# A change to a kernel

A Trainium2 kernel in Tile. Each change is traced through the code before it is run; then its result is given, and at the end why.

## The inputs

From the reference program:

~~~python
D_MODEL = 1024
BATCH = 1
SEQ = 512
DEPTH = 2
GRID_W = 64
HEAD_DIM = 64
Q_BLOCK = 128
ROPE_THETA = 10000.0
EPS = 1e-6
A_HEADS = 8
A_KV_HEADS = 2
B_HEADS = 8
B_Q_RANK = 384
B_KV_RANK = 256
B_NOPE = 64
B_ROPE = 32
B_V = 64
C_HEADS = 16
C_WIN_ROWS = 8
C_WIN_COLS = 16
D_FF = 4 * D_MODEL
A_Q = A_HEADS * HEAD_DIM
A_KV = A_KV_HEADS * HEAD_DIM
EVEN_SPLITS = (A_Q, A_Q + A_KV, A_Q + 2 * A_KV, A_Q + 2 * A_KV + B_Q_RANK,
               A_Q + 2 * A_KV + B_Q_RANK + B_KV_RANK)
EVEN_IN = A_Q + 2 * A_KV + B_Q_RANK + B_KV_RANK + B_ROPE
MIX_WIDTH = A_HEADS * HEAD_DIM + B_HEADS * B_V
C_WIDTH = C_HEADS * HEAD_DIM
N_EVEN = (DEPTH + 1) // 2
N_ODD = DEPTH // 2
kernel_name = "hybrid_gqa_mla_natten_encoder"
_drawn_inputs = setup_inputs
def setup_inputs(seed: int = 0) -> dict:
    key = jax.random.key(seed)
    ks = jax.random.split(key, 20)
    def w(k, shape, fan_in):
        return jax.random.normal(k, shape, jnp.float32) * (fan_in ** -0.5)
    def gain(k, shape):
        return 1.0 + 0.05 * jax.random.normal(k, shape, jnp.float32)
    return {
        "x": jax.random.normal(ks[0], (BATCH, SEQ, D_MODEL), jnp.float32),
        "norm_mix": gain(ks[1], (DEPTH, D_MODEL)),
        "ev_w_in": w(ks[2], (N_EVEN, D_MODEL, EVEN_IN), D_MODEL),
        "ev_a_q_norm": gain(ks[3], (N_EVEN, HEAD_DIM)),
        "ev_a_k_norm": gain(ks[4], (N_EVEN, HEAD_DIM)),
        "ev_b_q_norm": gain(ks[5], (N_EVEN, B_Q_RANK)),
        "ev_b_w_uq": w(ks[6], (N_EVEN, B_Q_RANK, B_HEADS * (B_NOPE + B_ROPE)), B_Q_RANK),
        "ev_b_kv_norm": gain(ks[7], (N_EVEN, B_KV_RANK)),
        "ev_b_w_ukv": w(ks[8], (N_EVEN, B_KV_RANK, B_HEADS * (B_NOPE + B_V)), B_KV_RANK),
        "ev_w_out": w(ks[9], (N_EVEN, MIX_WIDTH, D_MODEL), MIX_WIDTH),
        "od_w_qkv": w(ks[10], (N_ODD, D_MODEL, 3 * C_WIDTH), D_MODEL),
        "od_rpb": 0.1 * jax.random.normal(ks[11], (N_ODD, C_HEADS, 2 * C_WIN_ROWS - 1, 2 * C_WIN_COLS - 1), jnp.float32),
        "od_w_out": w(ks[12], (N_ODD, C_WIDTH, D_MODEL), C_WIDTH),
        "norm_ffn": gain(ks[13], (DEPTH, D_MODEL)),
        "ffn_w_up": w(ks[14], (DEPTH, D_MODEL, D_FF), D_MODEL),
        "ffn_w_down": w(ks[15], (DEPTH, D_FF, D_MODEL), D_FF),
        "final_norm": gain(ks[16], (D_MODEL,)),
    }
def setup_inputs(seed=0):
    import zlib
    import numpy as np
    out = dict(_drawn_inputs(seed))
    spreads = {}
    factors = {'norm_mix': 3.628,
     'ev_a_q_norm': 8.0,
     'ev_a_k_norm': 8.0,
     'ev_b_q_norm': 8.0,
     'ev_b_kv_norm': 8.0,
     'od_rpb': 7.032}
    for name, (base, spread) in spreads.items():
        noise = np.random.default_rng([zlib.crc32(name.encode()), seed]).standard_normal(out[name].shape)
        drawn = base * np.exp(spread * noise) if base else spread * noise
        out[name] = __import__('jax').numpy.asarray(drawn.astype(out[name].dtype))
    for name, factor in factors.items():
        out[name] = (out[name] * factor).astype(out[name].dtype)
    return out
~~~

## The kernel

This version passes the check below. Parts that the changes do not touch are left out, as marked.

~~~python
import math
from contextlib import ExitStack
import concourse.bass as bass
import concourse.tile as tile
from concourse import mybir
from concourse._compat import with_exitstack
F32 = mybir.dt.float32
F32R = mybir.dt.float32r
I32 = mybir.dt.int32
AF = mybir.ActivationFunctionType
ALU = mybir.AluOpType
AX = mybir.AxisListType
PSUM = bass.MemoryType.PSUM
S = 512
D = 1024
P = 128
KD = D // P
FF = 4 * D
EPS = 1e-6
NEG = -1e30
NSLOT = 30
ROWS = 8
COLS = 64
C_ID, C_I1, C_I2, C_ROPE = 0, 128, 178, 182
N_CST = C_ROPE + 4 * S
def f32(ap):
    return ap.bitcast(F32)
@with_exitstack
def encoder_kernel(ctx: ExitStack, tc: tile.TileContext, ins, out, dbg=None):
    nc = tc.nc
    PE, ACT, DVE, POOL, SP = nc.tensor, nc.scalar, nc.vector, nc.gpsimd, nc.sync
    big = ctx.enter_context(tc.tile_pool(name="big", bufs=1))
    wp = ctx.enter_context(tc.tile_pool(name="wp", bufs=3))
    scp = ctx.enter_context(tc.tile_pool(name="scp", bufs=6))
    pp = ctx.enter_context(tc.tile_pool(name="pp", bufs=5))
    tp = ctx.enter_context(tc.tile_pool(name="tp", bufs=6))
    ps = ctx.enter_context(tc.tile_pool(name="ps", bufs=1, space=PSUM))
    dr = ctx.enter_context(tc.tile_pool(name="dr", bufs=1, space=bass.MemoryType.DRAM))
    free = list(range(NSLOT))
    def take(n=1):
        assert len(free) >= n, "out of slots"
        got = [free.pop(0) for _ in range(n)]
        return got
    def give(*slots):
        free.extend(slots)
    cnt = [0]
    def nm(s):
        cnt[0] += 1
        return f"{s}_{cnt[0]}"
    class Slot:
        def __init__(self, dt=F32R):
            self.i = take()[0]
            self.t = big.tile([P, 1024], dt, tag=f"a{self.i}", name=nm("a"))
        def pair(self):
            return self.t.rearrange("p (a b) -> p a b", a=2)
        def free(self):
            give(self.i)
    def bank(tag, bufs):
        return ps.tile([P, 512], F32, tag=tag, bufs=bufs, name=nm(tag))
    def mmb():
        return bank("mm", 3)
    def sbk():
        return bank("s", 2)
    def stb():
        return bank("t", 2)
    def ob():
        return bank("o", 1)
    def scratch(dt=F32):
        return scp.tile([P, 512], dt, tag="sc", name=nm("sc"))
    def tiny(n, dt=F32):
        return tp.tile([P, n], dt, tag=f"ti{n}", name=nm("ti"))
    def keep(shape, dt, name):
        return big.tile(shape, dt, tag=name, name=name)
# ... lines 74 to 86 left out
    w_in = ins["ev_w_in"][0]
    def load_x(q, z=None):
        a, m = (0, 256) if z is None else (128 * z, 128)
        SP.dma_start(xq[q].t.rearrange("p (j d) -> p j d", j=4)[:, :, a : a + m],
                     xv[:, :, 256 * q + a : 256 * q + a + m])
# ... lines 92 to 98 left out
    POOL.dma_start(gs.t[48:56, 0:P], ins["final_norm"].rearrange("(k p) -> k p", p=P))
    def idle_work(n, b=None):
        b = b or ob()
        for _ in range(n):
            PE.matmul(b[:, 0:P], ones, ones, start=True, stop=True)
# ... lines 104 to 109 left out
    def gmix(l, k):
        return gT[:, 8 * l + k : 8 * l + k + 1]
    def gffn(l, k):
        return gT[:, 16 + 8 * l + k : 17 + 8 * l + k]
    def gfin(k):
        return gT[:, 32 + k : 33 + k]
    def rsqrt_steps(v, n, then):
        y = tiny(n)
        yi = y.bitcast(I32)
        DVE.tensor_scalar(yi, v.bitcast(I32), 1, None, op0=ALU.logical_shift_right)
        DVE.tensor_scalar(yi, yi, -1, 0x5F3759DF, op0=ALU.mult, op1=ALU.add)
        hv = tiny(n)
        DVE.tensor_scalar(hv, v, -0.5, 1.0, op0=ALU.mult, op1=ALU.mult)
        def newton(y, left):
            a = tiny(n)
            DVE.tensor_tensor(a, y, y, op=ALU.mult)
            DVE.tensor_tensor(a, a, hv, op=ALU.mult)
            y2 = tiny(n)
            DVE.scalar_tensor_tensor(y2, a, 1.5, y, op0=ALU.add, op1=ALU.mult)
            if left:
                soon(lambda: newton(y2, left - 1))
            else:
                then(y2)
        newton(y, 2)
    def rsqrt(v, n):
        got = []
        rsqrt_steps(v, n, got.append)
        return got[0]
    def chunk(parts, nk, ncol, heads=None, eng=None, first=False):
        raw = wp.tile([P, 1024], F32, tag="raw", bufs=4, name=nm("raw"))
        r3 = raw[:, 0 : nk * ncol].rearrange("p (k n) -> p k n", k=nk)
        for lo, n, src in parts:
            dst = r3[:, :, lo : lo + n]
            if len(src.shape) == 3:
                SP.dma_start(dst, src)
            else:
                for k in range(nk):
                    SP.dma_start(dst[:, k].rearrange("p (z m) -> p z m", z=src.shape[2]), src[:, k])
        hi = wp.tile([P, 1024], F32R, tag="whi", name=nm("whi"))
        lo_ = wp.tile([P, 1024], F32R, tag="wlo", name=nm("wlo"))
# ... lines 150 to 152 left out
        def low(to, src, high):
            z = lambda: (eng or DVE).tensor_tensor(to, src, f32(high), op=ALU.subtract)
            if eng:
                z()
            else:
                lows.append(z)
        if heads is None:
            if first:
                DVE.tensor_copy(hi[:, 0:m], raw[:, 0:m])
# ... lines 162 to 173 left out
        return v(hi), v(lo_), lows
    def rows(w, k0, nk):
        return w[k0 * P : (k0 + nk) * P, :].rearrange("(k p) n -> p k n", p=P)
    asked, ready, low_parts = [], [], []
    AHEAD = 2
    def plan(*spec, make=None):
        asked.append((make or chunk, spec))
        return len(asked) - 1
    def weights(i, ahead=AHEAD):
        while len(ready) < min(i + ahead + 1, len(asked)):
            make, spec = asked[len(ready)]
            hi, lo, lows = make(*spec)
            ready.append((hi, lo))
            low_parts.append(lows)
            give_low(len(ready) - fixed[0])
        give_low(i + 1)
        return ready[i]
    fixed = [0]
    given = [0]
    def give_low(n):
        while given[0] < n:
            for z in low_parts[given[0]]:
                z()
            given[0] += 1
    off_d, off_a = [], []
    def soon(z, later=None):
        if fixed[0]:
            (off_d if later is None else later).append(z)
        else:
            z()
    def soon_a(z):
        soon(z, off_a)
    def take_up(later, n=99):
        todo = later[:n]
        del later[:n]
        for z in todo:
            z()
    def catch_up():
        take_up(off_d)
        take_up(off_a)
    def finish_off():
        while off_d or off_a:
            catch_up()
    SEVEN = [(0, 0), (2, 2), (4, 5), (3, 3), (5, 4), (6, 1), (1, 6)]
    def seven_chunk(w, k0, c0):
        raw = wp.tile([P, 1024], F32, tag="raw", bufs=4, name=nm("raw"))
        SP.dma_start(raw[:, 0:512].rearrange("p (k n) -> p k n", k=2), rows(w, k0, 2)[:, :, c0 : c0 + 256])
        r = raw.rearrange("p (b n) -> p b n", n=P)
        POOL.tensor_tensor(r[:, 6], r[:, 0], r[:, 1], op=ALU.subtract)
        POOL.tensor_tensor(r[:, 4:6], r[:, 2:3].to_broadcast([P, 2, P]), r[:, 0:7:6], op=ALU.add)
        POOL.tensor_tensor(r[:, 7], r[:, 3], r[:, 5], op=ALU.subtract)
        hi = wp.tile([P, 1024], F32R, tag="whi", name=nm("whi"))
        lo = wp.tile([P, 1024], F32R, tag="wlo", name=nm("wlo"))
        ACT.activation(hi[:, 0:896], raw[:, 128:1024], AF.Copy)
        return hi, lo, [lambda: DVE.tensor_tensor(lo[:, 0:896], raw[:, 128:1024], f32(hi[:, 0:896]),
                                                  op=ALU.subtract)]
    class Seven:
        def __init__(self, nk):
            self.slots = {}
            self.raw = {}
            self.np = nk // 2
        def number(self, kp, b):
            return 3 * kp + b if b < 3 else 3 * self.np + 4 * kp + b - 3
        def at(self, kp, b):
            q = self.number(kp, b)
            return self.slots[q // 2].t.rearrange("p (q z n) -> p q z n", q=2, z=2)[:, q % 2]
        def sums(self, kp, raw):
            t = Slot(F32)
            self.raw[kp] = raw, t
            r, t_ = (s_.t.rearrange("p (b n) -> p b n", n=256) for s_ in (raw, t))
            POOL.tensor_tensor(t_[:, 0:2], r[:, 0:1].to_broadcast([P, 2, 256]), r[:, 1:3], op=ALU.subtract)
            POOL.tensor_tensor(t_[:, 2], r[:, 2], t_[:, 0], op=ALU.subtract)
            POOL.tensor_tensor(t_[:, 3], r[:, 3], t_[:, 2], op=ALU.subtract)
        def split(self, kp):
            for b in range(7):
                i = self.number(kp, b) // 2
                if i not in self.slots:
                    self.slots[i] = Slot()
            raw, t = self.raw.pop(kp)
            r, t_ = (s_.t.rearrange("p (b n) -> p b n", n=256) for s_ in (raw, t))
            b = 0
            while b < 7:
                q = self.number(kp, b)
                n = 2 if b in (3, 5) or (b < 2 and q % 2 == 0) else 1
                s_ = r[:, 1 + b : 1 + b + n] if b < 3 else t_[:, b - 3 : b - 3 + n]
                if n == 1:
                    d = self.at(kp, b)
                    hi, lo, s_ = d[:, 0], d[:, 1], s_[:, 0]
                else:
                    q = self.number(kp, b)
                    d = self.slots[q // 2].t.rearrange("p (q z n) -> p q z n", q=2, z=2)
                    hi, lo = d[:, :, 0], d[:, :, 1]
                ACT.activation(hi, s_, AF.Copy)
                DVE.tensor_tensor(lo, s_, f32(hi), op=ALU.subtract)
                b += n
            raw.free()
            t.free()
        def free(self):
            for s_ in self.slots.values():
                s_.free()
        def plan(self, w, c0, k0=0):
            return [plan(w, k0 + 2 * kp, c0, make=seven_chunk) for kp in range(self.np)]
        def run(self, ids, evac):
            bk = group(4)
            half = lambda b, z: b[:, 256 * z : 256 * z + 256]
            dst = [(0, 0), (1, 1), (1, 0), (2, 1), (2, 0), (3, 1), (3, 0)]
            for kp in range(self.np):
                hi, lo = weights(ids[kp])
                for n, ((a, b), (i, z)) in enumerate(zip(SEVEN, dst)):
                    x = self.at(kp, b)
                    wh, wl = (y[:, P * a : P * a + P] for y in (hi, lo))
                    o = half(bk[i], z)
                    PE.matmul(o, wh, x[:, 0], start=kp == 0 and n in (0, 1, 3, 5), stop=False, skip_group_check=True)
                    PE.matmul(o, wh, x[:, 1], start=False, stop=False, skip_group_check=True)
                    PE.matmul(o, wl, x[:, 0], start=False, stop=kp == self.np - 1, skip_group_check=True)
                    yield 0.355
            w_ = Slot(F32)
            r = w_.t.rearrange("p (b n) -> p b n", n=256)
            two = lambda b: b.rearrange("p (b n) -> p b n", n=256)
            ACT.activation(r[:, 1], half(bk[0], 0), AF.Copy)
            DVE.tensor_tensor(r[:, 0:4:3], r[:, 1:2].to_broadcast([P, 2, 256]), two(bk[1]), op=ALU.add)
            DVE.tensor_tensor(r[:, 1:3], r[:, 0:1].to_broadcast([P, 2, 256]), two(bk[2]), op=ALU.add)
            DVE.tensor_tensor(r[:, 0], r[:, 1], half(bk[2], 1), op=ALU.add)
            DVE.tensor_tensor(r[:, 1:3], r[:, 1:3], two(bk[3]), op=ALU.add)
            if not evac(w_):
                w_.free()
    flip = [0]
    def group(n):
        flip[0] ^= 1
        if flip[0]:
            return [sbk(), stb(), stb(), ob()][:n]
        return [mmb(), mmb(), mmb(), sbk()][:n]
    MM3 = 0.69
    def product(w, k0, xk, cols, evac, banks=None, kstep=2, stride=None, eng=None, order=None):
        nk = len(xk)
        runs = []
# ... lines 310 to 315 left out
        offs = [sum(m for _, m in cols[:j]) for j in range(len(cols))]
        ids = []
        for kk in range(0, nk, kstep):
            n = min(kstep, nk - kk)
            if len(runs) > 1 and stride:
                src = w[(k0 + kk) * P : (k0 + kk + n) * P, :].rearrange("(k p) (z m) -> p k z m", p=P, m=stride)
                parts = [(0, ncols, src[:, :, 0 : len(runs), runs[0][1] : runs[0][1] + runs[0][2]])]
            else:
                src = rows(w, k0 + kk, n)
                parts = [(o, m, src[:, :, c : c + m]) for o, c, m in runs]
            ids.append(plan(parts, n, ncols, None, eng))
        def run():
            bk = (banks or group)(len(cols))
            def one(kk, k, j):
                hi, lo = weights(ids[kk // kstep])
                x, o, m = xk[kk + k], offs[j], cols[j][1]
                mm3(bk[j][0:m, :], hi[:, k, o : o + m], lo[:, k, o : o + m], x[:, 0, :], x[:, 1, :],
                    kk + k == 0, kk + k == nk - 1)
            for kk in range(0, nk, kstep):
                n = min(kstep, nk - kk)
                last = kk + kstep >= nk
                for a in range(len(cols) if last else n):
                    for b in range(n if last else len(cols)):
                        one(kk, *((b, order[a] if order else a) if last else (a, b)))
                        yield MM3
                    if last:
                        j = order[a] if order else a
                        evac(j, bk[j][0 : cols[j][1], :])
        return run()
    def three(n):
        return [mmb() for _ in range(n)]
    def tiles(c0, n):
        return [(c0 + o, min(P, n - o)) for o in range(0, n, P)]
    def dense(w, xk, col0, ncols, evac, k0=0):
        for _ in product(w, k0, xk, tiles(col0, ncols), evac):
            pass
    class Fill:
        def __init__(self):
            self.q, self.credit = [], 0.0
        def add(self, name, gen):
            self.q.append((name, gen))
        def step(self):
            try:
                self.credit -= next(self.q[0][1])
            except StopIteration:
                self.q.pop(0)
        def run(self, us):
            self.credit += us
            while self.q and self.credit > 0:
                self.step()
            if not self.q:
                self.credit = 0.0
        def until(self, name):
            while any(n == name for n, _ in self.q):
                self.step()
            self.credit = min(self.credit, 0.0)
    fill = Fill()
    def mm3(o, wh, wl, xh, xl, first, last):
        PE.matmul(o, wh, xh, start=first, stop=False)
        PE.matmul(o, wh, xl, start=False, stop=False)
        PE.matmul(o, wl, xh, start=False, stop=last)
    def split_g(src, g, dst):
        ACT.activation(dst[:, 0, :], src, AF.Copy, scale=g)
        soon(lambda: DVE.scalar_tensor_tensor(dst[:, 1, :], src, g, f32(dst[:, 0, :]), op0=ALU.mult,
                                              op1=ALU.subtract))
    def sumsq_acc(k, acc, eng=None):
        sq = acc if k == 0 else scratch()
        ACT.activation(sq, hT[:, k, :], AF.Square)
        if k:
            (eng or POOL).tensor_tensor(acc, acc, sq, op=ALU.add)
    def compact_r(acc):
        b = stb()
        for i in range(4):
            PE.matmul(b[:, i : i + 1], acc[:, i * P : (i + 1) * P], ones[:, 0:1], start=True, stop=True)
        v = tiny(4)
        DVE.tensor_scalar(v, b[:, 0:4], 1.0 / D, EPS, op0=ALU.mult, op1=ALU.add)
        return rsqrt(v, 4)
    def bcast_cols(col_ap, nparts, bk):
        for i in range(4):
            PE.transpose(bk[0:nparts, i * P : (i + 1) * P], col_ap(i), ident)
    X = [Slot() for _ in range(KD)]
    acc = pp.tile([P, S], F32, tag="p", name=nm("acc"))
    def make_x(k):
        b = stb()
        for j in range(4):
            o = 256 * j + P * (k % 2)
            PE.transpose(b[:, j * P : (j + 1) * P], xq[k // 2].t[:, o : o + P], ident)
        bt = b.rearrange("p (r c) -> p c r", r=ROWS)
        x3 = X[k].t.rearrange("p (a c r) -> p a c r", a=2, r=ROWS)
        g = gmix(0, k)
        ACT.activation(x3[:, 0], bt, AF.Copy, scale=g)
        DVE.scalar_tensor_tensor(x3[:, 1], bt, g, f32(x3[:, 0]), op0=ALU.mult, op1=ALU.subtract)
        DVE.tensor_copy(hT[:, k, :].rearrange("p (c r) -> p c r", r=ROWS), bt)
    XP = [s_.pair() for s_ in X]
    sw16 = [q ^ 16 for q in range(32)]
    sw8 = [q ^ 8 for q in range(32)]
    def rope(src, cos, sin, mask, n=P, far=False):
        sh = scratch()
        if far:
# ... lines 415 to 436 left out
        DVE.tensor_scalar(v, v, 1.0, EPS, op0=ALU.mult, op1=ALU.add)
# ... lines 438 to 441 left out
    QA = []
    def stat(src, idx, total, lhs, bk, n):
        sq = scratch()
        ACT.activation(sq, src, AF.Square)
        PE.matmul(bk[0:n, :], lhs, sq, start=idx == 0, stop=idx == total - 1)
    def ind1(t):
        return cst[:, C_I1 + 10 * t : C_I1 + 10 * t + 10]
    def ind2(t):
        return cst[:, C_I2 + 2 * t : C_I2 + 2 * t + 2]
    QS = [Slot(F32) for _ in range(2)]
    def ev_q(t, b):
        stat(b, t, 4, ind1(t)[:, 0:8], hold["stq"], 8)
        ACT.activation(QS[t // 2].t[:, S * (t % 2) : S * (t % 2) + S], b, AF.Copy, scale=gT[:, 45:46])
    def rope_q(t):
        QA.append(Slot())
        src = QS[t // 2].t[:, S * (t % 2) : S * (t % 2) + S]
        if t:
            hold["rope"] = rope(src, cosA, sinA, sw16, far=True)
            return
        rt = rope(src, cosA, sinA, sw16)
        q = QA[t].pair()
        for e in range(2):
            a, z = 64 * e, 64 * (1 - e)
            ACT.activation(q[a : a + 64, e, :], rt[a : a + 64, :], AF.Copy)
            DVE.tensor_tensor(q[z : z + 64, e, :], rt[a : a + 64, :], f32(q[a : a + 64, e, :]), op=ALU.subtract)
# ... lines 467 to 469 left out
        held = tc.keep_in_program_order
        held(DVE.tensor_tensor(rt, rt, sh, op=ALU.add))
# ... lines 472 to 482 left out
    KA = [Slot() for _ in range(2)]
    VA = Slot()
# ... lines 485 to 502 left out
        DVE.tensor_tensor(kn, krot, bk, op=ALU.mult)
# ... lines 504 to 509 left out
    def ev_va(b):
        vs = scratch()
        ACT.activation(vs, b, AF.Copy)
        tb = stb()
        for i in range(4):
            PE.transpose(tb[:, i * P : (i + 1) * P], vs[:, i * P : (i + 1) * P], ident)
        for i in range(4):
            src = tb[:, i * P : (i + 1) * P].rearrange("p (v e) -> p v e", v=2)
            ACT.activation(VAv[:, i, :, 0:64], src, AF.Copy, scale=r0[:, i : i + 1])
            DVE.scalar_tensor_tensor(VAv[:, i, :, 64:128], src, r0[:, i : i + 1], f32(VAv[:, i, :, 0:64]),
                                     op0=ALU.mult, op1=ALU.subtract)
    def ev_cq(t, b):
        stat2(0, t, 2, b)
        cqS.append(Slot())
        split_g(b, gT[:, 40 + t : 41 + t], cqS[t].pair())
    def ev_ckv(t, b):
        stat2(1, t, 1, b)
        ckS.append(Slot())
        split_g(b, gT[:, 43 + t : 44 + t], ckS[t].pair())
    sqs = [None, None]
    def stat2(z, t, last, b):
        if t == 0:
            sqs[z] = Slot(F32)
        sq = sqs[z].t
        if t == 0:
            ACT.activation(sq[:, 0:512], b, AF.Square)
        else:
            ACT.activation(sq[:, 512:1024], b, AF.Square)
            POOL.tensor_tensor(sq[:, 0:512], sq[:, 0:512], sq[:, 512:1024], op=ALU.add)
    def q_scales():
        rs = stats_to_tok(hold["stq"], 8, "rsQ")
        sc = keep([P, 4, 8], F32, "scA")
        DVE.tensor_scalar(sc, rs, -0.125, 1.0, op0=ALU.mult, op1=ALU.mult)
        hold["scA"] = sc
    mt0 = [512, 640, 0, 128, 256, 384]
    banks = [mmb() for _ in range(3)] + [sbk(), sbk(), ob()]
    W = {}
    def load_w(k):
        hi, lo, lows = chunk([(0, 768, rows(w_in, k, 1)[:, :, 0:768])], 1, 768, first=k == 0)
        for z in lows:
            z()
        W[k] = hi, lo
    def use_w(k, m):
        hi, lo = (z[:, 0, mt0[m] : mt0[m] + P] for z in W[k])
        mm3(banks[m], hi, lo, XP[k][:, 0, :], XP[k][:, 1, :], k == 0, k == KD - 1)
# ... lines 555 to 577 left out
    for s_ in xq:
# ... lines 579 to 600 left out
    def ev_kr(b):
        kc, kl = scratch(), scratch()
        ACT.activation(kl[0:32, :], b[32:64, :], AF.Copy)
        DVE.tensor_tensor(kc[0:32, :], b[0:32, :], kl[0:32, :], op=ALU.add)
        kr = rope(kc, cosB, sinB, sw8, 32)
        bk = stb()
        bcast_cols(lambda i: r0[:, i : i + 1].to_broadcast([P, 32]), 32, bk)
        DVE.tensor_tensor(kr[0:32, :], kr[0:32, :], bk[0:32, :], op=ALU.mult)
        kp = kst.pair()
        ACT.activation(kp[0:32, 0, :], kr[0:32, :], AF.Copy)
        DVE.tensor_tensor(kp[0:32, 1, :], kr[0:32, :], f32(kp[0:32, 0, :]), op=ALU.subtract)
# ... lines 612 to 614 left out
        raw = scratch()[:, 0 : 32 * KD].rearrange("p (k n) -> p k n", k=KD)
# ... lines 616 to 640 left out
        for s_ in X:
            s_.free()
        yield 1.5
    w_uq, w_ukv = ins["ev_b_w_uq"][0], ins["ev_b_w_ukv"][0]
    def split(src, dst, then=lambda: None):
        def low():
            DVE.tensor_tensor(dst[:, 1, :], src, f32(dst[:, 0, :]), op=ALU.subtract)
            then()
        ACT.activation(dst[:, 0, :], src, AF.Copy)
        soon(low)
    QKV = [dict(Q=[], K=[], V=[]) for _ in range(2)]
    def projB(g, last):
        Q, K, V = (QKV[g][z] for z in "QKV")
# ... lines 654 to 656 left out
        def q_part():
            CQ = [s_.pair() for s_ in cqS]
# ... lines 659 to 682 left out
        def k_part():
            CK = [s_.pair() for s_ in ckS]
# ... lines 685 to 702 left out
        def v_part():
            CK = [s_.pair() for s_ in ckS]
# ... lines 705 to 732 left out
    w_out = ins["ev_w_out"][0]
    def out_proj(w, k0, ok, cols, name):
        def ev(j, b):
            m = cols[j]
            DVE.tensor_tensor(hT[:, m, :], hT[:, m, :], b, op=ALU.add)
        gen = product(w, k0, ok, [(P * m, P) for m in cols], ev, three if name else None)
        if name:
            return name, gen
        for _ in gen:
            pass
    O = []
    def fold(o, e):
        if e == 0:
            hold["pair"] = scratch()
        a, c, pair = 64 * e, scratch(), hold["pair"]
        ACT.activation(c[0:64, :], o[64:128, :], AF.Copy)
        def add():
            DVE.tensor_tensor(pair[a : a + 64, :], o[0:64, :], c[0:64, :], op=ALU.add)
            if e:
                O.append(Slot())
                soon_a(lambda o=O[-1]: split(pair, o.pair()))
        soon(add)
    def fixed_order():
        return tc.manual_schedule(engines={mybir.EngineType.PE, mybir.EngineType.Activation, mybir.EngineType.DVE,
                                           mybir.EngineType.Pool})
    def attend(heads, step):
        late_t, late_v = [], []
        def transpose(h, i, p):
            if i % 2 == 0:
                h["pt"] = Slot(), Slot()
            h3, l3 = (s_.t.rearrange("p (k q) -> p k q", k=4)[:, :, (i % 2) * P : (i % 2 + 1) * P] for s_ in h["pt"])
            tb = stb()
            for k in range(4):
                PE.transpose(tb[:, k * P : (k + 1) * P], p[:, k * P : (k + 1) * P], ident)
            t3 = tb.rearrange("p (k q) -> p k q", k=4)
            ACT.activation(h3, t3, AF.Copy)
            DVE.tensor_tensor(l3, t3, f32(h3), op=ALU.subtract)
            if i % 2:
                late_v.append((h, i // 2, h["pt"]))
        def values(h, half, pt):
            if half == 0:
                h["o"] = ob()
            o = h["o"]
            for k in range(4):
                for n, m in enumerate(pt):
                    PE.matmul(o[:, 256 * half : 256 * half + 256], h["vlhs"](k), m.t[:, 256 * k : 256 * k + 256],
                              start=k == 0 and n == 0, stop=k == 3 and n == 1, skip_group_check=True)
            for s_ in pt:
                s_.free()
            if half:
                fold(o, h["e"])
                h["after"]()
        def scores(h, i):
# ... lines 786 to 791 left out
            p = pp.tile([P, 512], F32, tag="p", name=nm("p"))
# ... lines 793 to 819 left out
            def done(i, t=t, e=e):
                if e == 1 and t < 3 and i == 0:
                    sum_q(t + 1)
                if i == 3 and e:
                    QA[t].free()
                    if t % 2:
                        KA[t // 2].free()
# ... lines 827 to 829 left out
    def heads_B(g):
        fill.until(f"v{g}")
        Q, K, V = (QKV[g][z] for z in "QKV")
        vv = [s_.t.rearrange("p (i h e) -> p i h e", i=2, h=4) for s_ in V]
        for j in range(4):
            q, k = Q[j].pair(), K[j].pair()
            def passes(i, q=q, k=k):
                ts = slice(i * P, (i + 1) * P)
                return [(q[0:96, 0, ts], k[0:96, 0, :]), (q[0:96, 1, ts], k[0:96, 0, :]),
                        (q[0:96, 0, ts], k[0:96, 1, :])]
            def done(i, j=j):
                if i == 3:
                    Q[j].free()
                    K[j].free()
            def after(j=j):
                if j == 3:
                    for s_ in V:
                        s_.free()
            yield dict(e=j % 2, done=done, after=after, scale=lambda i: hold["scB"][:, i : i + 1], passes=passes,
                       vlhs=lambda kt, j=j: vv[kt // 2][:, kt % 2, j, :])
    rate = {"A": 1.5, 0: 1.5, 1: 0.75}
    def all_heads():
        yield from heads_A()
        yield from heads_B(0)
        yield from heads_B(1)
    count = [0]
    def step(h, i):
        n = count[0]
        count[0] += 1
        if n == 35:
            ok = [s_.pair() for s_ in O]
            assert len(ok) == 4
            fill.add(*out_proj(w_out, 0, ok, [0, 1, 2], "out"))
            projB(1, True)
            fill.add(*out_proj(w_out, 0, ok, [3, 4, 5], "out"))
            fill.add(*out_proj(w_out, 0, ok, [6, 7], "out"))
        fill.run(1.5)
# ... lines 867 to 869 left out
    fill.add("z", latents())
    projB(0, False)
    attend(all_heads(), step)
    fill.until("out")
    ok = [s_.pair() for s_ in O[4:]]
    flip[0] = 1
    for c in range(2):
        out_proj(w_out, 4, ok, [4 * c + j for j in range(4)], None)
    for s_ in O:
        s_.free()
    O.clear()
    SIZES = (6, 8, 6, 12), (6, 10, 8, 8)
    def first_product(l):
        w = ins["ffn_w_up"][l]
        X = [Slot() for _ in range(KD)]
        acc = pp.tile([P, S], F32, tag="p", name=nm("acc"))
# ... lines 886 to 889 left out
        U, R = [], []
        rb = keep([P, S], F32, "rb")
        state = dict(c=SIZES[l][0], ids=None, plain=False)
        x7 = Seven(KD)
        def ev(j, b):
            U.append(Slot())
            t = scratch()
            DVE.scalar_tensor_tensor(t, b, 0.0, rb, op0=ALU.max, op1=ALU.mult)
            uu = scratch()
            ACT.activation(uu, t, AF.Square)
            split(uu, U[-1].pair())
        def norm():
            r = compact_r(acc)
            bk = stb()
            bcast_cols(lambda i: r[:, i : i + 1].to_broadcast([P, P]), P, bk)
            ACT.activation(rb, bk, AF.Copy)
        def x_sums(kp):
            raw = Slot(F32)
            for z in range(2):
                k = 2 * kp + z
                DVE.scalar_tensor_tensor(raw.t[:, S * z : S * z + S], hT[:, k, :], gffn(l, k), rb, op0=ALU.mult,
                                         op1=ALU.mult)
            x7.sums(kp, raw)
        def raw_evac(w_):
            ACT.activation(w_.t, w_.t, AF.Relu)
            ACT.activation(w_.t, w_.t, AF.Square)
            R.append(w_)
            return True
        def pair_evac(w_):
            raw_evac(w_)
            R.pop()
            for z in range(2):
                U.append(Slot())
                split(w_.t[:, S * z : S * z + S], U[-1].pair())
        def plain():
            four = product(w, 0, xp, tiles(0, 512), ev, lambda n: [mmb(), mmb(), mmb(), sbk()])
            two = product(w, 0, xp, tiles(512, 256), ev, lambda n: [sbk(), ob()], kstep=4)
            for n, _ in enumerate(four):
                if n == (11 if l == 0 else 13):
                    norm()
                if n == 14:
                    x_sums(0)
                    x_sums(1)
            for n, _ in enumerate(two):
                if n == 4:
                    x_sums(2)
                if n == 6:
                    x_sums(3)
            flip[0] = 1
            for s_ in X:
                s_.free()
            state["plain"] = True
        def later(c, n):
            if (c, n) in ((0, 2), (0, 10), (0, 18), (1, 4)):
                x7.split({(0, 2): 0, (0, 10): 1, (0, 18): 2, (1, 4): 3}[c, n])
        def ahead():
            state["ids"] = x7.plan(w, P * state["c"])
        def stage(n, raw=0):
            if not state["plain"]:
                plain()
            left = n + raw - len(U)
            while left:
                i = state["ids"]
                state["c"] += 2
                left -= 2
                if left:
                    ahead()
                for _ in x7.run(i, pair_evac if left >= raw else raw_evac):
                    pass
            if state["c"] == 32:
                x7.free()
            got = list(U), list(R)
            U.clear()
            R.clear()
            return got
        return stage, ahead, later
    def mlp(l):
        stage, ahead, later = first_product(l)
        w = ins["ffn_w_down"][l]
        k0 = 0
        for z, n in enumerate(SIZES[l][:3]):
            raw = SIZES[l][3] if z == 2 else 0
            U, R = stage(n, raw)
            up = [s_.pair() for s_ in U]
            def ev(m, b):
                DVE.tensor_tensor(hT[:, m, :], hT[:, m, :], b, op=ALU.add)
            gens = [product(w, k0, up, tiles(512 * c, 512), lambda j, b, c=c: ev(4 * c + j, b)) for c in range(2)]
            k0 += n
            if raw:
                u7 = Seven(raw)
                ids = [u7.plan(w, 256 * m, k0) for m in range(4)]
                u7.sums(0, R[0])
            else:
                ahead()
            every = 8 * n // u7.np if raw else 0
            for c, gen in enumerate(gens):
                for i, _ in enumerate(gen):
                    if z == 0:
                        later(c, i)
                    if raw:
                        kp, at = divmod(4 * n * c + i, every)
                        if at == 0 and kp + 1 < u7.np:
                            u7.sums(kp + 1, R[kp + 1])
                        if at == 2 and kp < u7.np:
                            u7.split(kp)
            for s_ in U:
                s_.free()
        for m in range(4):
            def evac(w_):
                h2 = hT[:, 2 * m : 2 * m + 2, :]
                DVE.tensor_tensor(h2, h2, w_.t.rearrange("p (z n) -> p z n", z=2), op=ALU.add)
            for _ in u7.run(ids[m], evac):
                pass
        u7.free()
    mlp(0)
    bx = dr.tile([16, 2, P, 256], F32, name="bx")
    R = Slot(F32)
    Fi = Slot(F32)
    Fe = Slot(F32)
    rpb = ins["od_rpb"][0]
    for qr in range(8):
        SP.dma_start(R.t[16 * qr : 16 * qr + 16, 0:248],
                       rpb.rearrange("h a b -> h (a b)")[:, (7 - qr) * 31 : (7 - qr) * 31 + 248])
    POOL.memset(Fi.t[:, 0:376], NEG)
    POOL.memset(Fe.t[:, 256:512], NEG)
    rv = R.t[:, 0:248].rearrange("p (k d) -> p d k", d=31)
    POOL.tensor_copy(Fi.t[:, 0:376].rearrange("p (j k) -> p j k", k=8)[:, 15:31, :], rv[:, 7:23, :])
    POOL.tensor_copy(Fe.t[:, 0:248].rearrange("p (j k) -> p j k", k=8), rv)
    bxv = bx.rearrange("h t (c r) k -> t c r h k", r=8)
    for c in range(16):
        SP.dma_start(bxv[0, c].rearrange("r h k -> r h k"), Fi.t[:, (15 - c) * 8 : (15 - c) * 8 + 256])
        v, off = (1, (7 - c) * 8) if c < 8 else (0, (23 - c) * 8)
        SP.dma_start(bxv[1, c][:, :, 128 * v : 128 * v + 128], Fe.t[:, off : off + 128])
        SP.dma_start(bxv[1, c][:, :, 128 - 128 * v : 256 - 128 * v], Fe.t[:, 256:384])
    R.free()
    Fi.free()
    Fe.free()
    X = [Slot() for _ in range(KD)]
    acc = pp.tile([P, S], F32, tag="p", name=nm("acc"))
    for k in range(KD):
        split_g(hT[:, k, :], gmix(1, k), X[k].pair())
    XP = [s_.pair() for s_ in X]
    w_qkv = ins["od_w_qkv"][0]
    def rows_r1():
        r1 = keep([P, 4], F32, "r1")
        DVE.tensor_copy(r1, compact_r(acc))
        bk = stb()
        bcast_cols(lambda i: r1[:, i : i + 1].to_broadcast([P, P]), P, bk)
        rb = keep([P, S], F32, "rb")
        ACT.activation(rb, bk, AF.Copy)
        hold["r1"], hold["rb"] = r1, rb
    PC = [{} for _ in range(8)]
    def projC(t):
        def ev(j, b):
            d = PC[t]
            n_ = scratch()
            if j == 0:
# ... lines 1047 to 1049 left out
                def up():
                    SP.dma_start(f32(ka[64:128, :, :]), f32(ka[0:64, :, :]))
                def down():
                    for z in range(2):
                        POOL.dma_start(f32(kb[64 * z : 64 * z + 64, :, :]), f32(ka[64:128, :, :]))
                    soon(up)
                soon_a(lambda: split(n_, ka, down))
            else:
# ... lines 1058 to 1063 left out
                def high():
                    ACT.activation(q[:, 0, :], n_, AF.Copy)
                    soon(low)
                def low():
                    DVE.tensor_tensor(lo, n_, f32(q[:, 0, :]), op=ALU.subtract)
                    POOL.dma_start(f32(q[0:64, 1, :]), f32(q[64:128, 0, :]))
                    POOL.dma_start(f32(q[64:128, 1, :]), f32(lo[64:128, :]))
                    soon(last)
                def last():
                    SP.dma_start(f32(q[64:128, 0, :]), f32(lo[0:64, :]))
                soon_a(high)
        return product(w_qkv, 0, XP, [(D * z + P * t, P) for z in range(2)], lambda j, b: ev(1 - j, b),
                       lambda n: [mmb() for _ in range(n)], kstep=4, stride=D, order=(1, 0))
    VC = {}
    def valuesC(g, banks):
        ids = [plan([(0, 256, rows(w_qkv, kk, 4)[:, :, 2 * D + 256 * g : 2 * D + 256 * g + 256])], 4, 256)
               for kk in (0, 4)]
        def run():
            bk = banks()
            VC[g] = []
            def one(c, k, i):
                hi, lo = (w[:, k, :] for w in weights(ids[c]))
                o = bk[i // 2][:, 256 * (i % 2) : 256 * (i % 2) + 256]
                x = XP[4 * c + k][:, :, i * P : (i + 1) * P]
                first = c == 0 and k == 0 and i % 2 == 0
                PE.matmul(o, x[:, 0], hi, start=first, stop=False, skip_group_check=True)
                PE.matmul(o, x[:, 0], lo, start=False, stop=False, skip_group_check=True)
                PE.matmul(o, x[:, 1], hi, start=False, stop=c == 1 and k == 3, skip_group_check=True)
            for k in range(4):
                for i in range(4):
                    one(0, k, i)
                    yield 0.355
            for i in range(4):
                for k in range(4):
                    one(1, k, i)
                    yield 0.355
                if i % 2:
                    VC[g].append(Slot())
                    v = VC[g][-1].t.rearrange("p (i h e) -> p i h e", i=2, h=4)
                    for ii in range(2):
                        src = bk[i // 2][:, 256 * ii : 256 * ii + 256].rearrange("p (h e) -> p h e", h=4)
                        r = hold["r1"][:, i - 1 + ii : i + ii]
                        ACT.activation(v[:, ii, :, 0:64], src, AF.Copy, scale=r)
                        soon(lambda v=v, ii=ii, src=src, r=r: DVE.scalar_tensor_tensor(
                            v[:, ii, :, 64:128], src, r, f32(v[:, ii, :, 0:64]), op0=ALU.mult, op1=ALU.subtract))
        return run()
    def attend_C(step):
        late = [None]
        def unit(h, u, s, first):
            d, e = h["d"], h["e"]
            q, k = d["Q"].pair(), d["K"][e].pair()
            if u < 3:
                lh = q[:, e, 128 + 128 * u : 256 + 128 * u]
                rh = [k[:, z, 128 * u : 128 * u + 256] for z in range(2)]
            else:
                lh = q[:, e, 0:128]
                rh = [k[:, z, :].rearrange("p (a b) -> p a b", b=128)[:, 0:4:3, :] for z in range(2)]
            for n in range(2):
                PE.matmul(s, lh, rh[n], start=first and n == 0, stop=n == 1, skip_group_check=True)
        def norm(p, tt):
            DVE.reciprocal(tt[:, 2:3], tt[:, 1:2])
            POOL.tensor_scalar(p, p, tt[:, 2:3], 1.0, op0=ALU.mult, op1=ALU.mult)
        def scores(h, us):
            sb = sbk()
            pt = pp.tile([P, 512], F32, tag="p", name=nm("p"))
# ... lines 1129 to 1134 left out
                DVE.tensor_tensor_reduce(h[u], sb[:, 256 * n : 256 * n + 256], h["bias"][:, 0 if u < 3 else 1, :],
                                         op0=ALU.add, op1=ALU.min, scale=-1.0, scalar=3e38, accum_out=tt[:, 0:1])
                got.append((h[u], tt))
            return got
        def turn(h, parts, c0, lo, w):
            pth, ptl = h["pt"]
            b = stb()
            for col, u, z in parts:
                PE.transpose(b[:, col : col + 128], h[u][:, 128 * z : 128 * z + 128], ident)
            ACT.activation(pth.t[:, lo : lo + 448], b[:, c0 : c0 + 448], AF.Copy)
            weigh(w)
            DVE.tensor_tensor(ptl.t[:, lo : lo + 448], b[:, c0 : c0 + 448], f32(pth.t[:, lo : lo + 448]),
                              op=ALU.subtract)
        def weigh(w):
            for p, tt in w:
                ACT.activation(p, p, AF.Exp, bias=tt[:, 0:1], scale=-1.0, accum_out=tt[:, 1:2])
# ... lines 1151 to 1168 left out
        def rest(w, us, ripe):
            fill.run(us)
            catch_up()
            if ripe:
                finish(ripe)
            fill.run(us)
            for x in w:
                norm(*x)
            catch_up()
            fill.run(us)
            catch_up()
        prev = ripe = None
        for n in range(16):
# ... lines 1182 to 1187 left out
            h["bias"] = scp.tile([P, 2, 256], F32, tag="bias", bufs=2, name=nm("bias"))
# ... lines 1189 to 1217 left out
    for n, _ in enumerate(first):
# ... lines 1219 to 1223 left out
    for _ in second:
# ... lines 1225 to 1232 left out
    LEAD, RATE_C = 11.0, 1.33
    def step(n):
        if n == 14:
            for s_ in X:
                s_.free()
        if n == 12:
            finish_off()
            assert len(O) == 5
            okC[:] = [s_.pair() for s_ in O]
            for x in rest:
                fill.add(*x)
# ... lines 1244 to 1253 left out
    for s_ in O:
        s_.free()
    O.clear()
    def last_mlp(l):
        stage, ahead, later = first_product(l)
        H = []
        G = []
        ss = keep([P, 8], F32, "ss")
        ov = out.rearrange("b (r c) d -> (b c) r d", r=ROWS)
        def half(j, c):
            return H[j].t[:, S * c : S * c + S]
        def add(j, c, b):
            DVE.tensor_tensor(half(j, c), half(j, c), b, op=ALU.add)
        def squares(j, c):
            sq = scratch()
            ACT.activation(sq, half(j, c), AF.Square, accum_out=ss[:, 4 * c + j : 4 * c + j + 1])
        def first_half(j):
            squares(j, 0)
            DVE.tensor_scalar(ss[:, j : j + 1], ss[:, j : j + 1], 1.0 / D, EPS, op0=ALU.mult, op1=ALU.add)
            DVE.tensor_tensor(half(j, 0), half(j, 0), G[0].t[:, 0:S], op=ALU.mult)
        def last_half(j):
# ... lines 1275 to 1286 left out
            SP.dma_start(dst[:, :, S:], half(j, 1))
        def down(k0, c, up, tail):
            nk = len(up)
            ids = [plan([(0, S, rows(ins["ffn_w_down"][l], k0 + k, 2)[:, :, S * c : S * c + S])], 2, S)
                   for k in range(0, nk, 2)]
            def run():
                banks = group(4)
                def use(k, j):
                    wh, wl = (x[:, k % 2, :] for x in weights(ids[k // 2]))
                    uh, ul = (up[k][:, z, j * P : (j + 1) * P] for z in range(2))
                    PE.matmul(banks[j], uh, wh, start=k == 0, stop=False)
                    PE.matmul(banks[j], uh, wl, start=False, stop=False)
                    PE.matmul(banks[j], ul, wh, start=False, stop=k == nk - 1)
                for k in range(nk - tail):
                    for j in range(4):
                        use(k, j)
                        if k0 == 0:
                            later(c, 4 * k + j)
                        if k0 == 0 and j == 3:
                            i = k
                            b = stb() if flip[0] == 0 else mmb()
                            for q in range(4):
                                PE.transpose(b[:, q * P : (q + 1) * P], hT[:, 4 * c + q, i * P : (i + 1) * P], ident)
                            ACT.activation(half(i, c), b, AF.Copy)
                for j in range(4):
                    for k in range(nk - tail, nk):
                        use(k, j)
                        if k0 == 0:
                            later(c, 4 * (nk - tail) + tail * j + k - nk + tail)
                    add(j, c, banks[j])
                    if k0 + nk == 32:
                        (first_half, last_half)[c](j)
                        if c == 0 and j == 3:
                            ACT.activation(tiny(1), ones[:, 0:1], AF.Sqrt)
            return run
        k0 = 0
        for n in SIZES[l]:
            U, _ = stage(n)
# ... lines 1325 to 1365 left out
_INS = ["x", "norm_mix", "ev_w_in", "ev_a_q_norm", "ev_a_k_norm", "ev_b_q_norm", "ev_b_w_uq", "ev_b_kv_norm",
        "ev_b_w_ukv", "ev_w_out", "od_w_qkv", "od_rpb", "od_w_out", "norm_ffn", "ffn_w_up", "ffn_w_down",
        "final_norm"]
def kernel(**inputs):
# ... lines 1370 to 1374 left out
    for name in _INS + ["cst"]:
        a = np.ascontiguousarray(inputs[name] if name != "cst" else constants())
        arrays[f"in_{name}_dram"] = a
        aps[name] = nc.dram_tensor(f"in_{name}_dram", a.shape, mybir.dt.from_np(a.dtype), kind="ExternalInput").ap()
    out = nc.dram_tensor("out_0_dram", (1, S, D), F32, kind="ExternalOutput").ap()
# ... lines 1380 to 1384 left out
~~~

## The check

Each version is built for the chip and then run in the instruction-level simulator with its race detector on. The run must end, and the outputs must be finite and agree with the reference within bounds. A version can fail by a data race, a semaphore race, a deadlock, NaN or inf, wrong values, a read of memory that it has not written, or a refusal by the build. The simulator fills memory that was never written with NaN and refuses most reads of bytes that still belong to an earlier tile. Tile gives a tile its slot at its first write; tiles of one tag take their slots in the order in which the code first writes them, while other ready work may be reordered; a deadlock over slots is found when the kernel is built.

## Change 1, to the kernel above

~~~diff
--- before.py
+++ after.py
@@ -215,13 +215,13 @@
         while off_d or off_a:
             catch_up()
     SEVEN = [(0, 0), (2, 2), (4, 5), (3, 3), (5, 4), (6, 1), (1, 6)]
-    def seven_chunk(w, k0, c0):
+    def seven_chunk(w, k0, c0, last=None):
         raw = wp.tile([P, 1024], F32, tag="raw", bufs=4, name=nm("raw"))
         SP.dma_start(raw[:, 0:512].rearrange("p (k n) -> p k n", k=2), rows(w, k0, 2)[:, :, c0 : c0 + 256])
         r = raw.rearrange("p (b n) -> p b n", n=P)
         POOL.tensor_tensor(r[:, 6], r[:, 0], r[:, 1], op=ALU.subtract)
         POOL.tensor_tensor(r[:, 4:6], r[:, 2:3].to_broadcast([P, 2, P]), r[:, 0:7:6], op=ALU.add)
-        POOL.tensor_tensor(r[:, 7], r[:, 3], r[:, 5], op=ALU.subtract)
+        (last or POOL).tensor_tensor(r[:, 7], r[:, 3], r[:, 5], op=ALU.subtract)
         hi = wp.tile([P, 1024], F32R, tag="whi", name=nm("whi"))
         lo = wp.tile([P, 1024], F32R, tag="wlo", name=nm("wlo"))
         ACT.activation(hi[:, 0:896], raw[:, 128:1024], AF.Copy)
@@ -237,13 +237,15 @@
         def at(self, kp, b):
             q = self.number(kp, b)
             return self.slots[q // 2].t.rearrange("p (q z n) -> p q z n", q=2, z=2)[:, q % 2]
-        def sums(self, kp, raw):
+        def sums(self, kp, raw, pin=False):
             t = Slot(F32)
             self.raw[kp] = raw, t
             r, t_ = (s_.t.rearrange("p (b n) -> p b n", n=256) for s_ in (raw, t))
-            POOL.tensor_tensor(t_[:, 0:2], r[:, 0:1].to_broadcast([P, 2, 256]), r[:, 1:3], op=ALU.subtract)
-            POOL.tensor_tensor(t_[:, 2], r[:, 2], t_[:, 0], op=ALU.subtract)
-            POOL.tensor_tensor(t_[:, 3], r[:, 3], t_[:, 2], op=ALU.subtract)
+            for z in (POOL.tensor_tensor(t_[:, 0:2], r[:, 0:1].to_broadcast([P, 2, 256]), r[:, 1:3], op=ALU.subtract),
+                      POOL.tensor_tensor(t_[:, 2], r[:, 2], t_[:, 0], op=ALU.subtract),
+                      POOL.tensor_tensor(t_[:, 3], r[:, 3], t_[:, 2], op=ALU.subtract)):
+                if pin:
+                    tc.keep_in_program_order(z)
         def split(self, kp):
             for b in range(7):
                 i = self.number(kp, b) // 2
@@ -271,8 +273,8 @@
         def free(self):
             for s_ in self.slots.values():
                 s_.free()
-        def plan(self, w, c0, k0=0):
-            return [plan(w, k0 + 2 * kp, c0, make=seven_chunk) for kp in range(self.np)]
+        def plan(self, w, c0, k0=0, last=None):
+            return [plan(w, k0 + 2 * kp, c0, last, make=seven_chunk) for kp in range(self.np)]
         def run(self, ids, evac):
             bk = group(4)
             half = lambda b, z: b[:, 256 * z : 256 * z + 256]
@@ -942,8 +944,8 @@
         def later(c, n):
             if (c, n) in ((0, 2), (0, 10), (0, 18), (1, 4)):
                 x7.split({(0, 2): 0, (0, 10): 1, (0, 18): 2, (1, 4): 3}[c, n])
-        def ahead():
-            state["ids"] = x7.plan(w, P * state["c"])
+        def ahead(last=None):
+            state["ids"] = x7.plan(w, P * state["c"], last=last)
         def stage(n, raw=0):
             if not state["plain"]:
                 plain()
@@ -953,7 +955,7 @@
                 state["c"] += 2
                 left -= 2
                 if left:
-                    ahead()
+                    ahead(DVE if left <= raw else None)
                 for _ in x7.run(i, pair_evac if left >= raw else raw_evac):
                     pass
             if state["c"] == 32:
@@ -963,9 +965,37 @@
             R.clear()
             return got
         return stage, ahead, later
+    bx = dr.tile([16, 2, P, 256], F32, name="bx")
+    def bias_rows():
+        R, Fi, Fe = Slot(F32), Slot(F32), Slot(F32)
+        rpb = ins["od_rpb"][0]
+        for qr in range(8):
+            SP.dma_start(R.t[16 * qr : 16 * qr + 16, 0:248],
+                           rpb.rearrange("h a b -> h (a b)")[:, (7 - qr) * 31 : (7 - qr) * 31 + 248])
+            yield
+        POOL.memset(Fi.t[:, 0:376], NEG)
+        POOL.memset(Fe.t[:, 256:512], NEG)
+        rv = R.t[:, 0:248].rearrange("p (k d) -> p d k", d=31)
+        POOL.tensor_copy(Fi.t[:, 0:376].rearrange("p (j k) -> p j k", k=8)[:, 15:31, :], rv[:, 7:23, :])
+        POOL.tensor_copy(Fe.t[:, 0:248].rearrange("p (j k) -> p j k", k=8), rv)
+        for _ in range(6):
+            yield
+        bxv = bx.rearrange("h t (c r) k -> t c r h k", r=8)
+        for c in range(16):
+            SP.dma_start(bxv[0, c].rearrange("r h k -> r h k"), Fi.t[:, (15 - c) * 8 : (15 - c) * 8 + 256])
+            yield
+            v, off = (1, (7 - c) * 8) if c < 8 else (0, (23 - c) * 8)
+            SP.dma_start(bxv[1, c][:, :, 128 * v : 128 * v + 128], Fe.t[:, off : off + 128])
+            yield
+            SP.dma_start(bxv[1, c][:, :, 128 - 128 * v : 256 - 128 * v], Fe.t[:, 256:384])
+            yield
+        for s_ in (R, Fi, Fe):
+            s_.free()
+        yield
     def mlp(l):
         stage, ahead, later = first_product(l)
         w = ins["ffn_w_down"][l]
+        bias = bias_rows()
         k0 = 0
         for z, n in enumerate(SIZES[l][:3]):
             raw = SIZES[l][3] if z == 2 else 0
@@ -977,8 +1007,8 @@
             k0 += n
             if raw:
                 u7 = Seven(raw)
-                ids = [u7.plan(w, 256 * m, k0) for m in range(4)]
-                u7.sums(0, R[0])
+                ids = [u7.plan(w, 256 * m, k0, DVE) for m in range(4)]
+                u7.sums(0, R[0], True)
             else:
                 ahead()
             every = 8 * n // u7.np if raw else 0
@@ -986,10 +1016,12 @@
                 for i, _ in enumerate(gen):
                     if z == 0:
                         later(c, i)
+                    if z == 1:
+                        next(bias, None)
                     if raw:
                         kp, at = divmod(4 * n * c + i, every)
                         if at == 0 and kp + 1 < u7.np:
-                            u7.sums(kp + 1, R[kp + 1])
+                            u7.sums(kp + 1, R[kp + 1], True)
                         if at == 2 and kp < u7.np:
                             u7.split(kp)
             for s_ in U:
@@ -1002,28 +1034,6 @@
                 pass
         u7.free()
     mlp(0)
-    bx = dr.tile([16, 2, P, 256], F32, name="bx")
-    R = Slot(F32)
-    Fi = Slot(F32)
-    Fe = Slot(F32)
-    rpb = ins["od_rpb"][0]
-    for qr in range(8):
-        SP.dma_start(R.t[16 * qr : 16 * qr + 16, 0:248],
-                       rpb.rearrange("h a b -> h (a b)")[:, (7 - qr) * 31 : (7 - qr) * 31 + 248])
-    POOL.memset(Fi.t[:, 0:376], NEG)
-    POOL.memset(Fe.t[:, 256:512], NEG)
-    rv = R.t[:, 0:248].rearrange("p (k d) -> p d k", d=31)
-    POOL.tensor_copy(Fi.t[:, 0:376].rearrange("p (j k) -> p j k", k=8)[:, 15:31, :], rv[:, 7:23, :])
-    POOL.tensor_copy(Fe.t[:, 0:248].rearrange("p (j k) -> p j k", k=8), rv)
-    bxv = bx.rearrange("h t (c r) k -> t c r h k", r=8)
-    for c in range(16):
-        SP.dma_start(bxv[0, c].rearrange("r h k -> r h k"), Fi.t[:, (15 - c) * 8 : (15 - c) * 8 + 256])
-        v, off = (1, (7 - c) * 8) if c < 8 else (0, (23 - c) * 8)
-        SP.dma_start(bxv[1, c][:, :, 128 * v : 128 * v + 128], Fe.t[:, off : off + 128])
-        SP.dma_start(bxv[1, c][:, :, 128 - 128 * v : 256 - 128 * v], Fe.t[:, 256:384])
-    R.free()
-    Fi.free()
-    Fe.free()
     X = [Slot() for _ in range(KD)]
     acc = pp.tile([P, S], F32, tag="p", name=nm("acc"))
     for k in range(KD):
~~~

### Trace

1. Hunks in order.
- `seven_chunk`: optional `last`; the write of block 7 of the `raw` tile may move from POOL to another engine.
- `Seven.sums`: the same three POOL subtractions, built in a tuple; with `pin`, each goes to `tc.keep_in_program_order`.
- `Seven.plan`: passes `last` on in the spec.
- `ahead(last=None)`; `stage` calls `ahead(DVE if left <= raw else None)`.
- `bx` is made before `mlp`; the table build becomes the generator `bias_rows` (three `Slot(F32)`, SP DMAs, POOL memsets and copies).
- `mlp`: `bias = bias_rows()`, `next(bias, None)` per trip at `z == 1`; `u7` plans take DVE, its sums are pinned.
- The inline table build after `mlp(0)` goes.

2. Do the new arguments reach their parameters? Inside the method, `plan(w, k0 + 2 * kp, c0, last, make=seven_chunk)` names the outer function, since class methods do not see class names. The spec is `(w, k0, c0, last)`, and `make(*spec)` fills the four parameters of `seven_chunk`. `u7.plan(w, 256 * m, k0, DVE)` gives c0, k0, last. `x7.plan(w, P * state["c"], last=last)` leaves k0 at 0. All bind.

3. Block 7 on DVE. `r[:, 7] = r[:, 3] - r[:, 5]`: `r[:, 3]` holds DMA data (columns 384 to 511), and `r[:, 5]` comes from POOL's `r[:, 4:6]`, traced before. The result is in bytes 3584 to 4095 of a 4096-byte row. Operands are fp32 in SBUF, both inputs starting at partition 0, so the different-quadrant hang of the VectorE page in the Trainium skill has no case here. The POOL-to-DVE edge is an ordinary tracked one on the same tile, and the ACT copy of `raw[:, 128:1024]` into `hi` is traced afterwards, so it depends on the DVE write. The value is the same fp32 subtraction.

4. When is DVE chosen in `stage`? For l=0, z=2: n=6, raw=12, left starts at 18. After decrements: 16, 14, 12 and so on. `left <= 12` switches to DVE; at left 0 no plan is made. In `last_mlp`, raw is 0, and `left <= 0` never holds inside `if left`. `ready` still fills in the order of `asked`: the `product` calls plan at call time, then `u7.plan` or `ahead`, as before. No id moves.

5. The low parts. `seven_chunk` still returns one DVE lambda for `lo`. The new DVE subtraction is traced at the chunk's creation, before that lambda, so no DVE instruction precedes something it needs. Raw's release needs DVE `low` and ACT `hi`, both downstream of the block 7 write. No cycle arises among the four `raw` buffers from this order.

6. Tuple in `sums`. Python evaluates the three calls left to right: t_0 and t_1, then t_2 from t_0, then t_3 from t_2. The order of the traced instructions is unchanged; only marking follows all three. Can the pin close a ring? Each pinned op needs `R[0]` or `R[kp+1]`, written by the ACT `Relu` and `Square` in `raw_evac`, all traced in `stage` before the loop, and slot t. Everything it waits for stands earlier in program text, so program order on POOL is a feasible order. The exact meaning of `keep_in_program_order`, and whether it minds being called after the next instruction, is not printed; the kernel already calls it on a DVE instruction's return value in `held(...)`. The Trainium skill does not say.

7. Does the generator finish? Yields: 8 in the `qr` loop, 6 after the copies, 48 in the `c` loop, 1 after the frees: 63. Trips at z=1: n=8, so each `product` has nk=8 and four columns. With kstep 2, the non-last steps kk=0,2,4 give 2·4=8 yields each, and kk=6 gives 4·2=8: 32. Two gens give 64 calls.
- Call 1 issues the qr=0 DMA; call 8 the qr=7 DMA.
- Call 9 runs the memsets and copies, and calls 10 to 14 are idle.
- Call 15 writes `bxv[0, 0]`; call 62 the last `bxv[1, 15]` piece.
- Call 63 frees the slots; call 64 gets None.
So all of `bx` is written and all three slots returned, with one call to spare.

8. Are there three slots left at z=1? `x7` has np=4, 28 blocks, 14 slots. `stage(8)` leaves U of 8, the `w_` slots freed because `pair_evac` returns None. X was freed in `plain`, the raw and t slots in `split`. 14+8=22, plus 3 is 25. At z=2, U 6, R 6 and `x7` 14 make 26 before `x7.free()`, a load the earlier version already carried. Hence whatever else is held, 25 fits where 26 did. By z=2 the three are back, so the later peaks keep their counts; only slot numbers rotate.

9. Do the rotated numbers hurt? Each tag `a{i}` has one buffer, and a new tile waits for the old one's accessors. R, Fi and Fe are freed in Python after their last reads are traced, and the release covers the SP DMAs that read Fi and Fe. A later first write of those tags waits on these DMAs, which stand before it in the text. SP DMAs of `bx` wait on POOL copies, which wait on the eight R loads, all earlier. Waiting backward only, there is no ring.

10. Do weight loads behind a waiting `bx` DMA on SP stall for ever? The `bx` DMA needs POOL's copies; POOL ahead of them may hold `seven_chunk` sums whose raw loads were traced earlier on SP. If the scheduler orders a later chunk's POOL sums first, its loads are ready work ordered with them. This costs time at most.

11. Coverage of each table. R rows 16·qr to 16·qr+15 cover 128 partitions, columns 0 to 247. Fi: memset 0 to 375, copy over j 15 to 30, that is columns 120 to 247; reads start at (15-c)·8, at most 120, and end at 376. Fe: copy 0 to 247, memset 256 to 511. Its reads: c=0 gives 56 to 183, c=8 gives 120 to 247, c=15 gives 64 to 191, and the NEG read is 256 to 383. Columns 248 to 255 are unread. For `bxv[1, c]`, v=1 writes 128:256 and 0:128; v=0 writes 0:128 and 128:256. Every half is written once.

12. The moved readers. `h["bias"]` in `attend_C` is partly left out, yet its fill comes after `mlp(0)` in the text, and `bx` is a pool DRAM tile as before, so tracking covers DRAM write to read. The removed block's waits were these same tile edges, which travel with it. `bx` is bound before `bias_rows` runs. `R`, `Fi`, `Fe` are local now; printed later code has its own `R` in `first_product` and `mlp`. In `mlp`, `U, R = stage(...)` does not touch the generator's locals.

13. The table build's neighbours: POOL memsets in SBUF fp32 and SP DMAs of SBUF to DRAM keep their legal shapes, and no PSUM is touched. `rpb` is an input, never written. `mlp` is called only with l=0, so `bx` is built once.

14. Weighing: no fault was met. The riskiest new access is the early use of three `big` slots with `bx` writes amid the second down product; it is closed by the count 25 against the earlier 26 and by 63 yields within 64 calls. What remains open is the unprinted behaviour of the pin on POOL and the scheduler's slot order, neither showing a ring in the printed lines. The version is expected to pass.

Verdict before the run: it passes the check (chance of passing: 85 in 100).

### Result

The version deadlocked.

~~~text
DeadlockException: Deadlock detected!
Tile bias_1311_7309 (needed by I-7310, InstDMACopy from kernel.py::1199) is waiting for a slot of tag 'bias' of pool 'scp' (bufs=2); all of that tag's slots are held by bias_1267_7082, bias_1287_7175.
Tile a_1103_5874 (needed by I-5878, InstActivation from kernel.py::268) is waiting for a slot of tag 'a4' of pool 'big' (bufs=1); all of that tag's slots are held by a_991_5124.
Tile a_1110_5920 (needed by I-5925, InstActivation from kernel.py::268) is waiting for a slot of tag 'a14' of pool 'big' (bufs=1); all of that tag's slots are held by a_1025_5388.
Tile whi_1121_5988 (needed by I-5990, InstActivation from kernel.py::227) is waiting for a slot of tag 'whi' of pool 'wp' (bufs=3); all of that tag's slots are held by whi_1100_5857, whi_1108_5906, whi_1118_5958.
Tile raw_1132_6103 (needed by I-6104, InstDMACopy from kernel.py::220) is waiting for a slot of tag 'raw' of pool 'wp' (bufs=4); all of that tag's slots are held by raw_1120_5983, raw_1123_6013, raw_1126_6043, raw_1129_6073.
If the tiles on a line above must be live at the same time, raise bufs= for their tag or give some of them another tag.
  line 1390, in kernel: with tile.TileContext(nc) as tc:
~~~

## Trying a fix

By the count of names, `a_991` and `a_1025` are `R[1]` and `R[3]`; `a_1103` and `a_1110` open `split(4)` and `split(5)`. `whi_1100`, `whi_1108` and `whi_1118` belong to the first three chunks of `u7`; its fourth waits for `whi`, later ones for `raw`. Those splits can read `R[4]` and `R[5]`, and the six ordinary down chunks have left `whi`. What lacks is the pinned sums, without which `R[1]` and `R[3]` stay. The change built all three POOL subtractions in a tuple before pinning the first. If a pin orders its instruction behind those already traced, the first waits for the third, which reads the second's result, and the second reads the first's: likely the ring. A repair can pin each before the next is traced, as `held(DVE.tensor_tensor(...))` does. The two bias holders are later heads' tiles.

~~~diff
--- before.py
+++ after.py
@@ -242,9 +242,8 @@
             self.raw[kp] = raw, t
             r, t_ = (s_.t.rearrange("p (b n) -> p b n", n=256) for s_ in (raw, t))
-            for z in (POOL.tensor_tensor(t_[:, 0:2], r[:, 0:1].to_broadcast([P, 2, 256]), r[:, 1:3], op=ALU.subtract),
-                      POOL.tensor_tensor(t_[:, 2], r[:, 2], t_[:, 0], op=ALU.subtract),
-                      POOL.tensor_tensor(t_[:, 3], r[:, 3], t_[:, 2], op=ALU.subtract)):
-                if pin:
-                    tc.keep_in_program_order(z)
+            held = tc.keep_in_program_order if pin else lambda z: z
+            held(POOL.tensor_tensor(t_[:, 0:2], r[:, 0:1].to_broadcast([P, 2, 256]), r[:, 1:3], op=ALU.subtract))
+            held(POOL.tensor_tensor(t_[:, 2], r[:, 2], t_[:, 0], op=ALU.subtract))
+            held(POOL.tensor_tensor(t_[:, 3], r[:, 3], t_[:, 2], op=ALU.subtract))
         def split(self, kp):
             for b in range(7):
~~~

Each subtraction is pinned while it is the newest POOL instruction, so an edge to those already traced can only point backward, and the sums can release `R[1]` and `R[3]`. No slot, operand or value changes. The risk is the unprinted meaning of the pin: if it ties POOL work outside a manual schedule to something later, the same deadlock returns with the same tiles. The existing use right after tracing favours the patch. Chance of passing: 58 in 100.

The patched version passed the check.

The pass confirms that the late pin calls caused the deadlock: all 18 pins stay, each now made before the next subtraction is traced. That the pin looks back at the newest traced Pool instruction fits the run, but no printed line shows it. The patch cures the fault for the check, though it was not run on a chip, and gives up no part of the change. No other printed pin is called late.

## Why change 1 failed

The rule that decides the case is when the pin is called. Python evaluates all three members of the tuple before the loop body runs, so each call's three Pool subtractions were already traced when the first of them went to `tc.keep_in_program_order`.

The six calls of `Seven.sums` in `mlp` pin 18 Pool instructions in the failing version and in the patched version alike. Pinning Pool work among the `seven_chunk` sums and the `split` calls is therefore not itself the fault. The patched version changes only the moment of the call, and with it the edges that the build gets. That such a late pin can tie an instruction to its own readers is inferred from the two runs. The rule of the pin itself is not printed.

Before the change, the sums carried no pin. Their order came from the tracked reads and writes on `raw` and `t` and from the slots, and the edge of such a read or write points from an instruction traced earlier to one traced later.

On a chip. The build stops while the instructions are being ordered, so no program exists and nothing reaches a chip.

The trace in hindsight. Step 6 went wrong. It said "The order of the traced instructions is unchanged; only marking follows all three", and then treated the marking as harmless. The order of tracing did stay the same, but the moment of the marking did not: the first pin was set when its own readers already existed. The step named the question, "whether it minds being called after the next instruction", and answered it with the printed `held(...)` call. There the addition is passed straight into the pin, with no later instruction traced between, so it is no precedent for a pin that comes after the whole tuple.

Its argument that program order on POOL is feasible is borne out by the patched version, which keeps every pin. It did not help the failing version, because it assumed that the pins asked for program order and nothing else. Step 14 left the pin open and weighed it as showing no ring.

Step 14 called the bias table the riskiest access; that move stands unchanged in the patched version. The counts of steps 4, 7, 8 and 11 hold on recount.

To carry over. When a change pins instructions in program order, check when each pin is called as well as what it pins. A tuple or list traces all its members before the first pin is set. Pass each instruction to the pin as it is traced, as the existing `held(...)` does; the feasibility of program order does not excuse a late call.
